# A change to a kernel

A Trainium2 kernel in raw Bass. Each change is traced through the code before it is run; then its result is given, and at the end why.

## The inputs

From the reference program:

~~~python
D_MODEL = 1024
BATCH = 1
SEQ = 256
DEPTH = 2
CONV_WIDTH = D_MODEL // 2
CONV_GROUPS = 8
CONV_K = 3
HEAD_DIM = 64
ATT_WIDTH = D_MODEL - CONV_WIDTH
ATT_HEADS = ATT_WIDTH // HEAD_DIM
IN_WIDTH = 3 * CONV_WIDTH + 3 * ATT_WIDTH
MOBA_BLOCK = 256
MOBA_TOPK = 3
QUERY_CHUNK = 32
ROPE_THETA = 10000.0
N_GROUPS = 4
EXPERTS_PER_GROUP = 4
N_EXPERTS = N_GROUPS * EXPERTS_PER_GROUP
TOP_K_IN_GROUP = 2
D_FF_EXPERT = D_MODEL // 4
EPS = 1e-6
NEG = -1e30
kernel_name = "hymba_conv_moba_hmoe_adaln"
_drawn_inputs = setup_inputs
def setup_inputs(seed: int = 0) -> dict:
    key = jax.random.key(seed)
    ks = jax.random.split(key, 24)
    f32 = jnp.float32
    D, L = D_MODEL, DEPTH
    def nrm(k, shape, s):
        return jax.random.normal(k, shape, f32) * s
    x = jax.random.normal(ks[0], (BATCH, SEQ, D), f32)
    c = jax.random.normal(ks[1], (BATCH, D), f32)
    offset = jax.random.randint(ks[2], (BATCH, 1), 0, 4096, dtype=jnp.int32)
    positions = offset + jnp.arange(SEQ, dtype=jnp.int32)[None, :]
    return {
        "x": x,
        "c": c,
        "positions": positions,
        "norm1_g": 1.0 + nrm(ks[3], (L, D), 0.02),
        "norm2_g": 1.0 + nrm(ks[4], (L, D), 0.02),
        "w_ada": nrm(ks[5], (L, D, 6 * D), 0.5 * D ** -0.5),
        "b_ada": nrm(ks[6], (L, 6 * D), 0.02),
        "w_in": nrm(ks[7], (L, D, IN_WIDTH), D ** -0.5),
        "conv_w": nrm(ks[8], (L, CONV_K, CONV_WIDTH), CONV_K ** -0.5),
        "q_norm_g": 1.0 + nrm(ks[9], (L, HEAD_DIM), 0.02),
        "k_norm_g": 1.0 + nrm(ks[10], (L, HEAD_DIM), 0.02),
        "conv_out_g": 1.0 + nrm(ks[11], (L, CONV_WIDTH), 0.02),
        "attn_out_g": 1.0 + nrm(ks[12], (L, ATT_WIDTH), 0.02),
        "w_out": nrm(ks[13], (L, D, D), D ** -0.5),
        "w_router_group": nrm(ks[14], (L, D, N_GROUPS), D ** -0.5),
        "b_router_group": nrm(ks[15], (L, N_GROUPS), 0.01),
        "w_router_expert": nrm(ks[16], (L, D, N_EXPERTS), D ** -0.5),
        "b_router_expert": nrm(ks[17], (L, N_EXPERTS), 0.01),
        "w_gate": nrm(ks[18], (L, N_EXPERTS, D, D_FF_EXPERT), D ** -0.5),
        "w_up": nrm(ks[19], (L, N_EXPERTS, D, D_FF_EXPERT), D ** -0.5),
        "w_down": nrm(ks[20], (L, N_EXPERTS, D_FF_EXPERT, D), D_FF_EXPERT ** -0.5),
    }
def setup_inputs(seed=0):
    import zlib
    import numpy as np
    out = dict(_drawn_inputs(seed))
    spreads = {}
    factors = {'norm1_g': 4.453,
     'norm2_g': 4.272,
     'q_norm_g': 8.0,
     'k_norm_g': 8.0,
     'conv_out_g': 6.026,
     'attn_out_g': 6.671,
     'b_router_group': 6.695,
     'b_router_expert': 8.0}
    for name, (base, spread) in spreads.items():
        noise = np.random.default_rng([zlib.crc32(name.encode()), seed]).standard_normal(out[name].shape)
        drawn = base * np.exp(spread * noise) if base else spread * noise
        out[name] = __import__('jax').numpy.asarray(drawn.astype(out[name].dtype))
    for name, factor in factors.items():
        out[name] = (out[name] * factor).astype(out[name].dtype)
    return out
~~~

## The kernel

This version passes the check below. Parts that the changes do not touch are left out, as marked.

~~~python
from contextlib import ExitStack
import concourse.bass as bass
import numpy as np
from concourse import mybir
ALU = mybir.AluOpType
ACT = mybir.ActivationFunctionType
AX = mybir.AxisListType
F32 = mybir.dt.float32
F32R = mybir.dt.float32r
I32 = mybir.dt.int32
P = 128
EPS = 1e-6
# ... lines 13 to 20 left out
RING = 6
RAW = 10
# ... lines 23 to 25 left out
def trunk(nc, x, c, positions, norm1_g, norm2_g, w_ada, b_ada, w_in, conv_w, q_norm_g, k_norm_g,
          conv_out_g, attn_out_g, w_out, w_rg, b_rg, w_re, b_re, w_gate, w_up, w_down, out):
    _, S, D = x.shape
    L = norm1_g.shape[0]
# ... lines 30 to 33 left out
    NE, _, F = w_gate.shape[1:]
# ... lines 35 to 37 left out
    T = S // P
    KD = D // P
# ... lines 40 to 43 left out
    NP = NE // 2
# ... lines 45 to 48 left out
    win_v = w_in.rearrange("l (k p) n -> l p k n", p=P)
# ... lines 50 to 55 left out
    with ExitStack() as ctx:
        def sb(name, shape, dt=F32):
            return ctx.enter_context(nc.sbuf_tensor(name, shape, dt))
        def sem(name):
            return ctx.enter_context(nc.semaphore(name))
        ps = ctx.enter_context(nc.psum_tensor("ps", [P, 8, 512], F32))
        raw = sb("raw", [P, RAW, 2048])
        whi = sb("whi", [P, RING, 1024], F32R)
        wlo = sb("wlo", [P, RING, 1024], F32R)
# ... lines 65 to 67 left out
        act_hi = sb("act_hi", [P, KD, S], F32R)
        act_lo = sb("act_lo", [P, KD, S], F32R)
        tokmaj = sb("tokmaj", [P, T, D])
# ... lines 71 to 80 left out
        ident = sb("ident", [P, P])
        ones = sb("ones", [P, P])
# ... lines 83 to 102 left out
        before = sb("before", [P, P])
# ... lines 104 to 108 left out
        logit4 = wflat[:, 2368:2368 + S]
# ... lines 110 to 122 left out
        xn_hi = act_hi[:, :, :].rearrange("p k s -> p (k s)").rearrange("p (t d) -> p t d", t=T)
        xn_lo = act_lo[:, :, :].rearrange("p k s -> p (k s)").rearrange("p (t d) -> p t d", t=T)
        hg = (qkT[:, :, :, :].rearrange("p w c s -> p (w c) s"),
              cbc[:, :, :, :].rearrange("p a c s -> p (a c) s"))
# ... lines 127 to 133 stand in the diff
        hidT = wflat[:, 1024:1536].rearrange("p (b k s) -> p b k s", b=2, k=2)
        r_land = qkT[:, :, :, :].rearrange("p w c s -> p (w c s)")
# ... lines 136 to 145 left out
        gqk_in = sem("gqk_in")
        rw_ready = sem("rw_ready")
# ... lines 148 to 153 stand in the diff
        gate_full = sem("gate_full")
        out_done = sem("out_done")
# ... lines 156 to 165 left out
        mod_ready = sem("mod_ready")
# ... lines 167 to 170 left out
        xn_ready = [sem(f"xn_ready{t}") for t in range(T)]
        xn_upper = sem("xn_upper")
        xT_done = sem("xT_done")
        hf_raw = sem("hf_raw")
# ... lines 175 to 231 left out
        scatter_done = sem("scatter_done")
# ... lines 233 to 249 left out
        chunks = [("A0", 0), ("A1", 0)]
# ... lines 251 to 253 left out
        steps_before = [sum(1 for kind, _ in chunks[:i] if kind != "G") for i in range(len(chunks))]
        chunk_units = [4 if kind in ("A0", "A1") else KD for kind, _ in chunks]
# ... lines 256 to 277 left out
        ring_slot, landed = {}, {}
        counts, pos = [0] * RAW, 0
        for unit in stream:
            if unit[0] == "x":
                continue
            r = pos % RAW
            counts[r] += 32 if unit[0] == "g" or unit[0] == "a" and unit[1] < 2 else 16
            ring_slot[unit], landed[unit] = r, counts[r]
            pos += 1
        block = ctx.enter_context(nc.Block())
        NPAR = 2 + 4 * L
        NLINES = 6
        @block.sync
        def _(sp):
            def load(unit):
                kind, l, i = unit
                r = ring_slot[unit]
                dst = raw[:, r, :]
                if kind == "a":
                    which, layer = chunks[l]
                    row = ada_v[layer, :, i, :]
                    if which in ("A0", "A1"):
                        c0 = 512 * int(which == "A1")
                        for j in range(2):
                            sp.dma_start(dst.rearrange("p (j v n) -> p j v n", j=2, v=2)[:, j, :, :],
                                         ada_v[layer, :, 2 * i + j, 0:2 * D].rearrange("p (v n) -> p v n", v=2)
                                         [:, :, c0:c0 + 512]).then_inc(raw_full[r], 16)
                        return
                    if which == "G":
                        src = row.rearrange("p (g n) -> p g n", g=2)[:, :, 2 * D:3 * D]
                        dst = dst.rearrange("p (g n) -> p g n", g=2)
                    else:
                        src = row[:, 0:2 * D] if which == "A" else row[:, 3 * D:5 * D]
# ... lines 311 to 319 stand in the diff
                                 wout_v[l, s, :, 2 * half:2 * half + 2, :]).then_inc(raw_full[r], 16)
                elif kind == "g":
                    e, h = i
                    parts = dst.rearrange("p (g k f) -> p g k f", g=2, k=4)
                    for g, w in enumerate((gate_v, up_v)):
                        sp.dma_start(parts[:, g, :, :], w[l, e, h]).then_inc(raw_full[r], 16)
                else:
                    sp.dma_start(dst.rearrange("p (k n) -> p k n", k=2), down_v[l, i]
                                 ).then_inc(raw_full[r], 16)
            def wait_free(unit):
                kind, l, i = unit
                if kind == "a":
                    sp.wait_ge(ada_used, units_before[l] + i + 1)
                elif kind == "w":
                    sp.wait_ge(lo_done, HALVES * l + 2 * i + 2)
                elif kind == "g":
                    sp.wait_ge(gu_used, 2 * (NP * l + i[0] // 2) + i[1] + 1)
                else:
                    sp.wait_ge(down_used, 2 * (NP * l + i // 2 + 1))
            def extra_loads(l):
                sp.wait_ge(over_known, l + 1)
                with sp.If(sp.value_load(over_i[0:1, l:l + 1], min_val=0, max_val=1) > 0):
                    sp.wait_ge(gu_used, 2 * NP * (l + 1))
                    for e in range(NE):
                        for part in range(3):
                            sp.wait_ge(x_used, 3 * NE * l + 3 * e + part)
                            if part < 2:
                                dst = stage.rearrange("p (g k f) -> p g k f", g=2, k=4)
                                for g, w in enumerate((gate_v, up_v)):
                                    sp.dma_start(dst[:, g, :, :], w[l, e, part]).then_inc(x_full, 16)
                            else:
                                sp.dma_start(stage.rearrange("p (k n) -> p k n", k=2), down_v[l, e]
                                             ).then_inc(x_full, 16)
                with sp.Else():
                    sp.sem_inc(x_full, X_LOADS)
            sp.dma_start(c_col[:, :], c.rearrange("a (p k) -> (a p) k", k=KD)).then_inc(c_landed, 16)
            holder = [None] * RAW
            for unit in stream:
                if unit[0] == "x":
                    extra_loads(unit[1])
                    continue
                r = ring_slot[unit]
                if holder[r] is not None:
                    wait_free(holder[r])
                holder[r] = unit
                load(unit)
            for t in range(T):
                sp.wait_ge(res_ready, T * (L - 1) + t + 1)
                sp.dma_start(out_v[:, t, :], res[:, t, :]).then_inc(out_done, 16)
            sp.wait_ge(out_done, 16 * T)
        @block.gpsimd
        def _(pool):
# ... lines 372 to 377 left out
            pool.memset(ident[:, :], 0.0).then_inc(pool_step, 1)
# ... lines 379 to 397 left out
            def load(dst, src):
                pool.dma_start(dst, src).then_inc(par_in, 16)
# ... lines 400 to 402 left out
            pool.wait_ge(mod_ready, 2)
# ... lines 404 to 406 left out
            for l in range(L):
                for w, dst in ((w_rg, rg_in), (w_re, re_in)):
                    rows = w[l].rearrange("(h p k) n -> h p (k n)", h=2, k=4)
                    for h in range(2):
                        load(dst[:, l, h, :], rows[h])
# ... lines 412 to 430 left out
        def _(act):
# ... lines 432 to 436 left out
            def lines(dst, src):
                act.dma_start(dst, src).then_inc(lines_in, 16)
# ... lines 439 to 444 left out
            lines(mix_rows[2 * L:5 * L, :], conv_w.rearrange("l r n -> (l r) n"))
            def split_half(l, i):
                n = HALVES * l + i
# ... lines 448 to 457 stand in the diff
                split_half(l, 2 * u)
                split_half(l, 2 * u + 1)
            def ada_out(kind, l):
                q = chunk_of[(kind, l)]
                act.wait_ge(ada_used, units_before[q + 1])
                if q > 0:
                    act.wait_ge(mod_sum, steps_before[q])
                if kind == "M":
                    act.wait_ge(gate_full, 16 * (l + 1))
                act.activation(mod_rows[:, :], ps[:, 6, :], ACT.Copy).then_inc(mod_evac, 1)
# ... lines 468 to 471 left out
            def norm_evac(m, banks):
                act.wait_ge(mod_ready, m + 2 if m > 0 else 1)
                for bank in banks:
                    act.wait_ge(xT_done, 4 * m + bank + 1)
                    for j in (2 * bank, 2 * bank + 1):
                        ins = act.activation(hf[:, j, :], ps[:, bank, (j % 2) * S:(j % 2 + 1) * S],
                                             ACT.Identity, scale=mod_t[:, m % 2, 1, j:j + 1],
                                             bias=mod_t[:, m % 2, 0, j:j + 1])
                    ins.then_inc(hf_act, 1)
# ... lines 481 to 485 left out
                           ACT.Copy).then_inc(crep_ready, 1)
            act.wait_ge(crep_ready, 3)
# ... lines 488 to 508 stand in the diff
                ins.then_inc(hf_act, 1)
            for l in range(L):
                n0 = HALVES * l
                m = 2 * l
                if l > 0:
                    act.activation(stat[:, 62:63], eps_col, ACT.Sqrt)
                    for t in range(T):
                        act.wait_ge(res_ready, T * (l - 1) + t + 1)
                        act.activation(tokmaj[:, t, :], res[:, t, :], ACT.Square, accum_out=stat[:, t:t + 1]
# ... lines 518 to 524 stand in the diff
                    bank = (4, 0)[w]
                    for t in range(T):
                        ins = act.activation(tokmaj[:, t, w * AW:(w + 1) * AW], ps[:, bank + t, :],
# ... lines 528 to 538 left out
                def pT_out(u):
                    act.wait_ge(pT_done, 4 * l + u + 1)
# ... lines 541 to 546 stand in the diff
                qk_out(1)
                split(l, 7)
# ... lines 549 to 552 left out
                act.activation(cb, ps[:, 2:4, :].rearrange("p a (b s) -> p (a b) s", s=S),
                               ACT.Copy).then_inc(proj_evac, 1)
                split(l, 8)
                split(l, 9)
                act.wait_ge(unit_used, n0 + 16)
                act.activation(cc, ps[:, 4:6, :].rearrange("p a (b s) -> p (a b) s", s=S),
                               ACT.Copy).then_inc(proj_evac, 1)
                split(l, 10)
                act.wait_ge(rw_ready, 1)
                for w in range(2):
                    act.wait_ge(qkT_done, 2 * l + w + 1)
                    bank = (0, 2)[w]
                    act.activation(qkT[:, w, :, :],
                                   ps[:, bank:bank + 2, :].rearrange("p a (b s) -> p (a b) s", s=S),
# ... lines 567 to 569 left out
                split(l, 11)
                split_half(l, 24)
                pT_out(0)
                pT_out(1)
                split_half(l, 25)
                exps(2)
                exps(3)
                split(l, 13)
                pT_out(2)
                pT_out(3)
                split_half(l, 28)
# ... lines 581 to 585 left out
                act.activation(cb[:, 0, :], ps[:, 7, S:2 * S], ACT.Sqrt, scale=1.0 / CW,
                               bias=eps_col).then_inc(croot, 1)
                split_half(l, 29)
# ... lines 589 to 591 left out
                ada_out("M", l)
# ... lines 593 to 608 left out
                act.activation(tokmaj[:, 0, :].rearrange("p (h k q) -> p h q k", h=2, k=4),
                               res[:, 0, :].rearrange("p (h q k) -> p h q k", h=2, k=4),
                               ACT.Copy, scale=stat[:, 0:1]).then_inc(xn_ready[0], 1)
                act.wait_ge(xn_ready[0], m + 1)
                act.activation(xn_hi[:, 0, :], tokmaj[:, 0, :], ACT.Copy).then_inc(xhi_ready, 1)
                root(m, 1)
                act.wait_ge(rstd_ready, T * l + 2)
                act.activation(tokmaj[:, 1, 512:D].rearrange("p (k q) -> p q k", k=4),
                               res[:, 1, 512:D].rearrange("p (q k) -> p q k", k=4),
                               ACT.Copy, scale=stat[:, 1:2]).then_inc(xn_upper, 1)
                act.wait_ge(mod_ready, m + 2)
                for pair, bank in ((1, 5), (3, 1)):
                    act.wait_ge(xT_done, 4 * m + pair + 1)
                    for j in (2 * pair, 2 * pair + 1):
                        ins = act.activation(hf[:, j, :], ps[:, bank, (j % 2) * S:(j % 2 + 1) * S],
# ... lines 624 to 626 left out
                act.wait_ge(xn_ready[1], m + 1)
                act.wait_ge(xn_upper, l + 1)
                act.activation(xn_hi[:, 1, :], tokmaj[:, 1, :], ACT.Copy).then_inc(xhi_ready, 1)
                act.wait_ge(rows_done, l + 1)
                act.activation(logit4, ps[:, 4, 0:S], ACT.Copy).then_inc(rows_ready, 1)
                if l + 1 < L:
                    ada_out("A", l + 1)
                def piece_out(q, g):
                    act.wait_ge(gather_done, 4 * (NQ * l + q) + g + 1)
                    bank = g if q == 0 else 1
                    for j in range(2):
                        k = 2 * g + j
                        ins = act.activation(hg[q % 2][:, k, :], ps[:, bank, j * S:(j + 1) * S], ACT.Identity,
# ... lines 640 to 646 left out
                for a in range(4):
                    act.wait_ge(selT_done, 4 * l + a + 1)
                    act.activation(selT[:, 4 * a:4 * a + 4, :],
                                   ps[:, 4 + a, :].rearrange("p (b s) -> p b s", s=P), ACT.Copy
                                   ).then_inc(selT_ready, 1)
                def y_high(p):
                    for n in range(2):
                        act.wait_ge(yg_ready, 2 * (NP * l + p) + n + 1)
# ... lines 655 to 669 stand in the diff
                    act.wait_ge(gu_used, 2 * E + 2)
                    if p >= 2:
# ... lines 672 to 677 left out
                        act.wait_ge(down_used, 2 * (E - 1))
                    act.activation(hidT[:, p % 2, :, :], ps[:, 0, 0:2 * P].rearrange("p (k s) -> p k s", k=2),
# ... lines 680 to 686 stand in the diff
                    for k in range(KD):
                        ins = act.activation(hfx[:, k, :], ps[:, k // 2, (k % 2) * S:(k % 2 + 1) * S],
# ... lines 689 to 702 left out
        def _(dve):
# ... lines 704 to 713 left out
            def split_half(l, i):
                n = HALVES * l + i
                dve.wait_ge(hi_done, n + 1)
                dve.tensor_tensor(wlo[:, slot(n), :],
                                  raw[:, ring_slot[("w", l, i // 2)], (i % 2) * 1024:(i % 2 + 1) * 1024],
                                  whi[:, slot(n), :].bitcast(F32), ALU.subtract).then_inc(lo_done, 1)
            def split(l, u):
                split_half(l, 2 * u)
                split_half(l, 2 * u + 1)
            def square_sum(t, cols, out):
                return dve.tensor_tensor_reduce(out=tokmaj[:, t, cols], in0=res[:, t, cols], in1=res[:, t, cols],
                                                scale=1.0, scalar=0.0, op0=ALU.mult, op1=ALU.add,
                                                accum_out=out)
            def token_scale(m, t):
                dve.wait_ge(rstd_root, T * m + t + 1)
                link(dve.reciprocal(stat[:, t:t + 1], stat[:, 2 + t:3 + t]))
                dst, src = tokmaj[:, t, :], res[:, t, :]
                if m % 2:
                    dst = dst.rearrange("p (h k q) -> p h q k", h=2, k=4)
                    src = src.rearrange("p (h q k) -> p h q k", h=2, k=4)
                dve.tensor_scalar(dst, src, stat[:, t:t + 1], None, ALU.mult).then_inc(xn_ready[t], 1)
# ... lines 735 to 765 left out
            dve.tensor_tensor(r_sum[:, :], ident[:, 0:NR], ident[:, 32:32 + NR], ALU.add).then_inc(rsum_ready, 1)
            for i in (2, 3):
                dve.wait_ge(rsum_ready, i - 1)
                dve.tensor_tensor(r_sum[:, :], r_sum[:, :], ident[:, 32 * i:32 * i + NR], ALU.add
# ... lines 770 to 777 left out
            def first_modulation(a):
# ... lines 779 to 783 left out
                dve.scalar_tensor_tensor(out=mod_t[:, 0, 1, ks], in0=mod_t[:, 0, 1, ks], scalar=1.0,
                                         in1=mod_col[:, 0, ks, 6 * L], op0=ALU.add, op1=ALU.mult
                                         ).then_inc(mod_ready, 1)
            def modulation(kind, l):
                h = 0 if kind == "A" else 1
                step = steps_before[chunk_of[(kind, l)]]
                dve.wait_ge(mod_sum, step + 1)
# ... lines 791 to 794 left out
                dve.wait_ge(mod_read, step + 1)
                dve.scalar_tensor_tensor(out=mod_t[:, h, 1, :], in0=mod_t[:, h, 1, :], scalar=1.0,
                                         in1=mod_col[:, h, :, (6 + h) * L + l], op0=ALU.add, op1=ALU.mult
                                         ).then_inc(mod_ready, 1)
# ... lines 799 to 803 left out
            def activation_parts(l, banks):
                for bank in banks:
                    dve.wait_ge(hf_act, 6 * l + bank + 1)
                    js = slice(2 * bank, 2 * bank + 2)
                    link(dve.tensor_copy(act_hi[:, js, :], hf[:, js, :]))
                    dve.tensor_tensor(act_lo[:, js, :], hf[:, js, :], act_hi[:, js, :].bitcast(F32),
                                      ALU.subtract).then_inc(act_ready, 1)
            first_modulation(0)
# ... lines 812 to 821 stand in the diff
                    for t in range(T):
# ... lines 823 to 829 stand in the diff
                    dve.wait_ge(crep_ready, 4)
                for w in range(2):
                    for s in range(2):
                        for half in range(2):
                            hs = slice(half * HH, half * HH + HH)
                            ins = dve.tensor_tensor(
# ... lines 836 to 841 stand in the diff
                    cols = slice(w * AW, (w + 1) * AW)
                    squares = wflat[:, w * 1024:(w + 1) * 1024]
                    link(dve.tensor_tensor(squares.rearrange("p (t d) -> p t d", t=T), tokmaj[:, :, cols],
                                           tokmaj[:, :, cols], ALU.mult))
# ... lines 846 to 849 left out
                split(l, 6)
                head_squares(1)
                split(l, 7)
                dve.wait_ge(qk_root, l + 1)
                link(dve.reciprocal(stat[:, 4:36], stat[:, 4:36]))
                for t in range(T):
                    qk = tokmaj[:, t, :].rearrange("p (h d) -> p h d", d=HD)
# ... lines 857 to 859 left out
                    for s in range(2):
                        for w in range(2):
                            ins = dve.tensor_tensor(
                                parts[s][:, w * AW:(w + 1) * AW].rearrange("p (h d) -> p h d", d=HD),
                                tokmaj[:, t, w * AW:(w + 1) * AW].rearrange("p (h d) -> p h d", d=HD),
# ... lines 865 to 867 left out
                    q4 = tokmaj[:, t, :].rearrange("p (h a d) -> p h a d", a=2, d=HH)
# ... lines 869 to 872 left out
                    split(l, 8 + t)
                split(l, 10)
# ... lines 875 to 972 left out
                dve.tensor_scalar(tokmaj[:, 1, 0:512].rearrange("p (k q) -> p q k", k=4),
                                  res[:, 1, 0:512].rearrange("p (q k) -> p q k", k=4),
                                  stat[:, 1:2], None, ALU.mult).then_inc(xn_ready[1], 1)
                dve.wait_ge(mod_ready, m + 2)
                for pair, bank in ((0, 4), (2, 0)):
                    dve.wait_ge(xT_done, 4 * m + pair + 1)
# ... lines 979 to 1059 left out
                def y_parts(p):
# ... lines 1061 to 1065 left out
                        dve.tensor_tensor(y_f[:, cols], ps[:, 2 + n, :], gates[:, 1, cols], ALU.mult
                                          ).then_inc(yg_ready, 1)
# ... lines 1068 to 1082 stand in the diff
                                             in0=ps[:, 0, F:2 * F].rearrange("p (q k) -> p q k", k=2),
                                             scalar=cw[:, p:p + 1],
                                             in1=sil[:, p % 2, :].rearrange("p (q k) -> p q k", k=2),
                                             op0=ALU.mult, op1=ALU.mult
# ... lines 1087 to 1093 stand in the diff
                    return dve.tensor_tensor(row, row, ps[:, 4 + 2 * t:6 + 2 * t, :], ALU.add)
                dve.wait_ge(over_known, l + 1)
# ... lines 1096 to 1123 left out
        def _(pe):
            def ada_acc(kind, l, ks):
                q = chunk_of[(kind, l)]
                if ks[0] == 0 and q > 0:
                    pe.wait_ge(mod_evac, steps_before[q])
                    before_q = sum(1 for name, _ in chunks[:q] if name == "G")
                    if before_q:
                        pe.wait_ge(gate_row_ready, before_q)
                for k in ks:
                    unit = ("a", q, k)
                    pe.wait_ge(raw_full[ring_slot[unit]], landed[unit])
                    for i in range(4):
                        row = 2 * k + i // 2 if q < 2 else k
                        ins = pe.matmul(ps[32 * i:32 * i + 32, 6, :], c_rep[:, row, :],
                                        raw[:, ring_slot[unit], i * 512:(i + 1) * 512],
                                        start=(k == 0), stop=(k == chunk_units[q] - 1), skip_group_check=True)
                    ins.then_inc(ada_used, 1)
            def first_cols(a):
                pe.wait_ge(mod_evac, a + 1)
                if a > 0:
                    pe.wait_ge(mod_read, a)
                for j in range(4):
                    ins = pe.matmul(ps[:, 7, 2 * j:2 * j + 2], mod_rows[:, j * P:(j + 1) * P], rowsel2[:, :],
                                    start=True, stop=True)
                ins.then_inc(mod_sum, 1)
            def ada_cols(kind, l):
# ... lines 1150 to 1152 left out
                    pe.wait_ge(mod_read, steps_before[q])
                for j in range(4):
# ... lines 1155 to 1160 stand in the diff
                    for pair, bank in enumerate(banks):
                        if m % 2 and t == T - 1 and pair == 2:
                            pe.wait_ge(xn_upper, m // 2 + 1)
                        for j in (2 * pair, 2 * pair + 1):
                            ins = pe.transpose(ps[:, bank, (j % 2) * S + t * P:(j % 2) * S + (t + 1) * P],
                                               tokmaj[:, t, j * P:(j + 1) * P], ident[:, :])
                        if t == T - 1:
                            ins.then_inc(xT_done, 1)
            acts = (act_hi, act_lo)
            def wait_half(l, i):
# ... lines 1171 to 1179 stand in the diff
            pe.wait_ge(crep_ready, 2)
            ada_acc("A0", 0, range(0, 1))
            pe.wait_ge(lines_in, 16 * NLINES)
            for h in range(2):
                for k in range(KD):
# ... lines 1185 to 1187 left out
                    pe.transpose(ps[:, 4, c0:c0 + 8 * L], rows, ident[0:8 * L, 0:8 * L])
            for j in range(KC):
                c0 = 16 * L * KD + 5 * L * j
# ... lines 1191 to 1212 stand in the diff
                                    ins = pe.matmul(ps[:, bank + j // 2, (j % 2) * S:(j % 2 + 1) * S],
                                                    w[pw][:, kk * 512 + j * P:kk * 512 + (j + 1) * P],
                                                    acts[pa][:, k, :], start=(k == 0 and p == 0 and j % 2 == 0),
                                                    stop=(k == KD - 1 and p == 2), skip_group_check=True)
                        else:
                            for t in range(T):
                                for p, (pa, pw) in enumerate(PASSES):
                                    ins = pe.matmul(ps[:, bank + t, :], acts[pa][:, k, t * P:(t + 1) * P],
                                                    w[pw][:, kk * 512:(kk + 1) * 512],
                                                    start=(k == 0 and p == 0), stop=(k == KD - 1 and p == 2))
                    ins.then_inc(unit_used, 1)
                for u in range(6):
                    i, part = u % 3, u // 3
                    if l == 0 and i == 2 and part == 0:
                        pe.wait_ge(hf_raw, 1)
                    elif i == 2 and part == 0:
                        pe.wait_ge(act_ready, 4 * l + 4)
                    for half in range(2):
                        if i == 0:
                            pe.wait_ge(act_ready, 4 * l + 2 * part + half + 1)
# ... lines 1233 to 1240 stand in the diff
                    for cpair in range(H // 2):
                        for t in range(T):
                            a0 = (cpair % 2) * S + t * P
                            ins = pe.transpose(ps[:, bank + cpair // 2, a0:a0 + P],
                                               tokmaj[:, t, w * AW + cpair * P:w * AW + (cpair + 1) * P],
                                               ident[:, :])
# ... lines 1247 to 1250 left out
                def scores(u):
                    for h, bank, _ in heads(u):
                        rows = slice((h % 2) * HD, (h % 2) * HD + HD)
                        for t in range(T):
                            cols = slice(0, P) if t == 0 else slice(P, 384)
                            ins = pe.matmul(ps[:, bank, cols], qkT[rows, 0, h // 2, t * P:(t + 1) * P],
                                            qkT[rows, 1, h // 2, 0:(t + 1) * P], start=True, stop=True)
                    ins.then_inc(scores_done, 1)
                def probs_T(u):
                    pe.wait_ge(exp_done, 4 * l + u + 1)
                    for h, bank, p in heads(u):
                        for q in range(3):
                            ins = pe.transpose(ps[:, bank, q * P:(q + 1) * P], p[:, q * P:(q + 1) * P],
                                               ident[:, :])
# ... lines 1265 to 1276 left out
                for half in range(4):
                    in_half(12 + half, 4, 2 * half, True)
                ada_acc("G", l, range(0, 4))
# ... lines 1280 to 1282 left out
                ada_acc("G", l, range(4, 8))
# ... lines 1284 to 1311 left out
                def out_half(s, half, t, ns):
                    w = wait_half(l, 24 + 4 * s + half)
# ... lines 1314 to 1342 left out
                for half in range(4):
                    out_half(1, half, 1, (1,)).then_inc(unit_used, 1)
# ... lines 1345 to 1381 left out
                def gather(q, g):
                    if q > 0:
                        pe.wait_ge(hg_ready, 4 * (NQ * l + q) + g)
                    bank = g if q == 0 else 1
                    for j in range(2):
                        k = 2 * g + j
                        for t in range(T):
                            for part in range(2):
                                ins = pe.matmul(ps[:, bank, j * S:(j + 1) * S], xn[part][:, t, k * P:(k + 1) * P],
                                                sel[:, t, 256 * q:256 * (q + 1)], start=(t == 0 and part == 0),
                                                stop=(t == T - 1 and part == 1))
                    ins.then_inc(gather_done, 1)
                def gate_up(p, h):
# ... lines 1395 to 1398 left out
                    for i in range(2):
                        unit = ("g", l, (2 * p + i, h))
                        pe.wait_ge(raw_full[ring_slot[unit]], landed[unit])
                        ws.append(raw[:, ring_slot[unit], :].rearrange("p (g k f) -> p g k f", g=2, k=4))
                    for kk in range(4):
                        k = 4 * h + kk
                        if p % 2 == 0 and kk % 2 == 0:
                            pe.wait_ge(hg_ready, 4 * (NQ * l + p // 2) + k // 2 + 1)
                        for i in range(2):
                            c0 = (p % 2) * P + i * SLOTS
                            ins = pe.matmul(ps[i * SLOTS:(i + 1) * SLOTS, 0, :], hg[p // 2 % 2][:, k, c0:c0 + SLOTS],
                                            ws[i][:, :, kk, :], start=(k == 0), stop=(k == KD - 1),
                                            skip_group_check=True)
                    ins.then_inc(gu_used, 1)
                def hid_transpose(p):
                    E = NP * l + p
                    pe.wait_ge(hid_ready, E + 1)
                    for kk in range(2):
                        ins = pe.transpose(ps[:, 0, kk * P:(kk + 1) * P], hid[:, p % 2, kk * P:(kk + 1) * P], ident[:, :])
                    ins.then_inc(hidT_done, 1)
                def down(p):
# ... lines 1420 to 1422 left out
                    for i in range(2):
                        unit = ("d", l, 2 * p + i)
                        pe.wait_ge(raw_full[ring_slot[unit]], landed[unit])
                        ws.append(raw[:, ring_slot[unit], :])
                    for n in range(2):
                        if p > 0:
                            pe.wait_ge(yg_ready, 2 * (E - 1) + n + 1)
                        for kk in range(2):
                            for i in range(2):
                                c0 = kk * D + n * 512
                                ins = pe.matmul(ps[i * SLOTS:(i + 1) * SLOTS, 2 + n, :],
                                                hidT[:, p % 2, kk, i * SLOTS:(i + 1) * SLOTS], ws[i][:, c0:c0 + 512],
                                                start=(kk == 0), stop=(kk == 1), skip_group_check=True)
                        ins.then_inc(down_used, 1)
                def scatter(p, ns=(0, 1)):
# ... lines 1438 to 1453 stand in the diff
                for g in range(4):
                    gather(0, g)
# ... lines 1456 to 1458 left out
                if l + 1 < L:
                    pe.wait_ge(mod_ready, m + 3)
                pe.wait_ge(over_known, l + 1)
                for p in range(NP):
                    for t in range(T):
                        i = 2 * p + t
                        ins = pe.transpose(ps[:, 4 + i // 4, (i % 4) * P:(i % 4 + 1) * P],
                                           sel[:, t, p * P:(p + 1) * P].bitcast(F32), ident[:, :])
# ... lines 1467 to 1475 left out
                for p in range(NP - 1):
# ... lines 1477 to 1484 left out
                    if p >= 2:
                        scatter(p - 2)
# ... lines 1487 to 1491 left out
                gate_up(NP - 1, 1)
                scatter(NP - 3, (0,))
# ... lines 1494 to 1502 stand in the diff
                        for t in range(T):
                            c0 = (k % 2) * S + t * P
                            ins = pe.transpose(ps[:, k // 2, c0:c0 + P], tokmaj[:, t, k * P:(k + 1) * P], ident[:, :])
# ... lines 1506 to 1508 left out
                    for e in range(NE):
                        loads = X_LOADS * l + 16 * 5 * e
                        for half in range(2):
                            pe.wait_ge(x_full, loads + 32 * (half + 1))
                            w = stage.rearrange("p (g k f) -> p g k f", g=2, k=4)
                            for kk in range(4):
                                k = 4 * half + kk
                                for t in range(T):
                                    ins = pe.matmul(ps[:, t, :], hfx[:, k, t * P:(t + 1) * P], w[:, :, kk, :],
# ... lines 1518 to 1520 left out
                        for t in range(T):
                            for kk in range(2):
                                c0 = (2 * t + kk) * P
                                ins = pe.transpose(ps[:, 2, c0:c0 + P], hid[:, t, kk::2], ident[:, :])
# ... lines 1525 to 1527 left out
                        for t in range(T):
                            for kk in range(2):
                                for n in range(2):
                                    c0 = kk * D + n * 512
                                    ins = pe.matmul(ps[:, 4 + 2 * t + n, :], hidT_x[:, t, kk, :], stage[:, c0:c0 + 512],
# ... lines 1533 to 1538 stand in the diff
                    pe.sem_inc(x_hidT, NE)
_INS = ["x", "c", "positions", "norm1_g", "norm2_g", "w_ada", "b_ada", "w_in", "conv_w", "q_norm_g",
        "k_norm_g", "conv_out_g", "attn_out_g", "w_out", "w_router_group", "b_router_group",
        "w_router_expert", "b_router_expert", "w_gate", "w_up", "w_down"]
def kernel(**inputs):
# ... lines 1544 to 1552 left out
    shape = tuple(inputs["x"].shape)
# ... lines 1554 to 1557 left out
~~~

## The check

Each version is built for the chip and then run in the instruction-level simulator with its race detector on. The run must end, and the outputs must be finite and agree with the reference within bounds. A version can fail by a data race, a semaphore race, a deadlock, NaN or inf, wrong values, a read of memory that it has not written, or a refusal by the build. The simulator fills memory that was never written with NaN and refuses most reads of bytes that still belong to an earlier tile.

## Change 1, to the kernel above

~~~diff
--- before.py
+++ after.py
@@ -127,7 +127,7 @@
         sel = whi[:, 0:2, :]
         selT = wlo[:, 0:2, :].rearrange("p a (b s) -> p (a b) s", s=P)
         y_pair = (whi[:, 2, :], wlo[:, 2, :])
-        y_last = tuple(a[:, 0:4, :].rearrange("p k s -> p (k s)") for a in (act_hi, act_lo))
+        y_spare = (whi[:, 5, :], wlo[:, 5, :])
         y_f = v_sb[:, :, :].rearrange("p t d -> p (t d)")
         sil = wflat[:, 0:2 * F].rearrange("p (b f) -> p b f", b=2)
         hid = wflat[:, 2 * F:4 * F].rearrange("p (b f) -> p b f", b=2)
@@ -148,6 +148,7 @@
         lines_in = sem("lines_in")
         lines_T = sem("lines_T")
         raw_full = [sem(f"raw_full{r}") for r in range(RAW)]
+        w_rest = sem("w_rest")
         gate_bias = sem("gate_bias")
         gate_row_ready = sem("gate_row_ready")
         gate_out = sem("gate_out")
@@ -311,9 +312,11 @@
                     sp.dma_start(dst, src).then_inc(raw_full[r], 16)
                 elif kind == "w" and i < 12:
                     blk, half = in_unit(i)
-                    sp.dma_start(dst.rearrange("p (k n) -> p k n", k=4),
-                                 win_v[l, :, 4 * half:4 * half + 4, blk * 512:(blk + 1) * 512]
-                                 ).then_inc(raw_full[r], 16)
+                    step = 2 if unit == ("w", 0, 0) else 4
+                    for k0 in range(0, 4, step):
+                        sp.dma_start(dst.rearrange("p (k n) -> p k n", k=4)[:, k0:k0 + step, :],
+                                     win_v[l, :, 4 * half + k0:4 * half + k0 + step, blk * 512:(blk + 1) * 512]
+                                     ).then_inc(w_rest if k0 else raw_full[r], 16)
                 elif kind == "w":
                     s, half = (i - 12) // 2, i % 2
                     sp.dma_start(dst.rearrange("p (k n) -> p k n", k=2),
@@ -448,10 +451,14 @@
                 unit = ("w", l, i // 2)
                 r = ring_slot[unit]
                 act.wait_ge(raw_full[r], landed[unit])
+                if n == 1:
+                    act.wait_ge(w_rest, 16)
                 if n >= RING:
                     act.wait_ge(unit_used, n - RING + 1)
                 if l > 0 and i < RING and slot(n) < 3:
                     act.wait_ge(scatter_done, (NP + 1) * l)
+                elif l > 0 and i == 2:
+                    act.wait_ge(scatter_done, (NP + 1) * l - 2)
                 act.activation(whi[:, slot(n), :], raw[:, r, (i % 2) * 1024:(i % 2 + 1) * 1024], ACT.Copy
                                ).then_inc(hi_done, 1)
             def split(l, u):
@@ -488,21 +495,22 @@
             act.activation(sincos[:, :, :, :], ang[:, 0:2, :, :], ACT.Sin).then_inc(crep_ready, 1)
             for t in range(T):
                 root(0, t)
+            ada_out("A0", 0)
+            split_half(0, 0)
+            norm_evac(0, range(2))
+            split_half(0, 1)
+            split(0, 1)
             for bank in (2, 3):
                 act.wait_ge(xT_done, bank + 1)
                 ins = act.activation(hf[:, 2 * bank:2 * bank + 2, :],
                                      ps[:, bank, :].rearrange("p (j s) -> p j s", j=2), ACT.Copy)
             ins.then_inc(hf_raw, 1)
-            ada_out("A0", 0)
-            split_half(0, 0)
-            norm_evac(0, range(2))
-            split_half(0, 1)
-            for u in range(1, 5):
-                split(0, u)
+            split(0, 2)
             ada_out("A1", 0)
-            act.wait_ge(mod_ready, 2)
-            act.wait_ge(hf_raw, 1)
             for bank in (2, 3):
+                split_half(0, 4 + bank)
+                act.wait_ge(mod_ready, 2)
+                act.wait_ge(hf_raw, 1)
                 for j in (2 * bank, 2 * bank + 1):
                     ins = act.activation(hf[:, j, :], hf[:, j, :], ACT.Identity, scale=mod_t[:, 0, 1, j:j + 1],
                                          bias=mod_t[:, 0, 0, j:j + 1])
@@ -518,7 +526,7 @@
                                        ).then_inc(rstd_sum, 1)
                         root(m, t)
                     norm_evac(m, range(4))
-                    for i in range(3, 10):
+                    for i in range(3, 8):
                         split_half(l, i)
                 def qk_out(w):
                     act.wait_ge(unit_used, n0 + 8 + 2 * w)
@@ -541,6 +549,7 @@
                     b0 = PAIR_BANK[u]
                     act.activation(work[:, u // 2, 2 * (u % 2):2 * (u % 2) + 2, :], ps[:, b0:b0 + 2, 0:384],
                                    ACT.Copy).then_inc(pT_ready, 1)
+                split(l, 4)
                 split(l, 5)
                 qk_out(0)
                 split(l, 6)
@@ -655,15 +664,12 @@
                         if n == 0 and p > 0 and p != NP - 2:
                             act.wait_ge(scatter_done, (NP + 1) * l + p - int(p == NP - 1))
                         cols = slice(n * 512, (n + 1) * 512)
-                        y_hi = (y_last if p == NP - 2 else y_pair)[0]
+                        y_hi = (y_spare if p == NP - 2 else y_pair)[0]
                         act.activation(y_hi[:, cols], y_f[:, cols], ACT.Copy).then_inc(yhi_ready, 1)
                 for p in range(NP):
                     E = NP * l + p
                     q = p // 2 + 1
                     if p == NP - 1:
-                        if l + 1 < L:
-                            for i in range(3):
-                                split_half(l + 1, i)
                         y_high(p - 1)
                     if q < NQ:
                         piece_out(q, 2 * (p % 2))
@@ -680,7 +686,11 @@
                                    ACT.Copy).then_inc(hidT_ready, 1)
                     if 0 < p < NP - 1:
                         y_high(p - 1)
+                if l + 1 < L:
+                    split(l + 1, 0)
                 y_high(NP - 1)
+                if l + 1 < L:
+                    split_half(l + 1, 2)
                 act.wait_ge(over_known, l + 1)
                 with act.If(act.value_load(over_i[0:1, l:l + 1], min_val=0, max_val=1) > 0):
                     act.wait_ge(x_in, l + 1)
@@ -812,10 +822,12 @@
             split_half(0, 0)
             activation_parts(0, range(2))
             split_half(0, 1)
-            for u in range(1, 5):
+            for u in range(1, 3):
                 split(0, u)
             first_modulation(1)
-            activation_parts(0, range(2, 4))
+            for bank in (2, 3):
+                split_half(0, 4 + bank)
+                activation_parts(0, range(bank, bank + 1))
             for l in range(L):
                 n0 = HALVES * l
                 if l > 0:
@@ -823,7 +835,7 @@
                         token_scale(2 * l, t)
                 if l > 0:
                     activation_parts(l, range(4))
-                    for i in range(3, 10):
+                    for i in range(3, 8):
                         split_half(l, i)
                 if l == 0:
                     dve.wait_ge(gqk_in, 32)
@@ -836,6 +848,7 @@
                                 trig[:, s, :, w, hs], sincos[:, 1 - s, :, :],
                                 g_qk[:, l, w, hs].unsqueeze(1).to_broadcast([P, T, HH]), ALU.mult)
                 link(ins)
+                split(l, 4)
                 split(l, 5)
                 def head_squares(w):
                     dve.wait_ge(proj_evac, 5 * l + 1 + w)
@@ -1068,15 +1081,12 @@
                     for n in range(2):
                         dve.wait_ge(yhi_ready, 2 * (NP * l + p) + n + 1)
                         cols = slice(n * 512, (n + 1) * 512)
-                        y_hi, y_lo = y_last if p == NP - 2 else y_pair
+                        y_hi, y_lo = y_spare if p == NP - 2 else y_pair
                         dve.tensor_tensor(y_lo[:, cols], y_f[:, cols], y_hi[:, cols].bitcast(F32), ALU.subtract
                                           ).then_inc(ylo_ready, 1)
                 for p in range(NP):
                     E = NP * l + p
                     if p == NP - 1:
-                        if l + 1 < L:
-                            for i in range(3):
-                                split_half(l + 1, i)
                         y_parts(p - 1)
                     dve.wait_ge(sil_done, E + 1)
                     dve.scalar_tensor_tensor(out=hid[:, p % 2, :].rearrange("p (k q) -> p q k", k=2),
@@ -1087,7 +1097,11 @@
                                              ).then_inc(hid_ready, 1)
                     if 0 < p < NP - 1:
                         y_parts(p - 1)
+                if l + 1 < L:
+                    split(l + 1, 0)
                 y_parts(NP - 1)
+                if l + 1 < L:
+                    split_half(l + 1, 2)
                 def moe_row(t):
                     dve.wait_ge(scatter_done, (NP + 1) * l + NP + t)
                     row = res[:, t, :].rearrange("p (a b) -> p a b", a=2)
@@ -1155,6 +1169,18 @@
                     rows = mod_rows[:, j * P:(j + 1) * P] if kind == "A" else mod_rows[:, j::4]
                     ins = pe.matmul(ps[:, 7, 4 * j:4 * j + 4], rows, rowsel[:, :], start=True, stop=True)
                 ins.then_inc(mod_sum, 1)
+            def spin(bank, n):
+                for _ in range(n):
+                    pe.matmul(ps[:, bank, 0:P], ident[:, :], ones[:, :], start=True, stop=True)
+            def first_transposes(banks):
+                for t in range(T):
+                    pe.wait_ge(xn_ready[t], 1)
+                    for bank in banks:
+                        for j in (2 * bank, 2 * bank + 1):
+                            ins = pe.transpose(ps[:, bank, (j % 2) * S + t * P:(j % 2) * S + (t + 1) * P],
+                                               tokmaj[:, t, j * P:(j + 1) * P], ident[:, :])
+                        if t == T - 1:
+                            ins.then_inc(xT_done, 1)
             def transposes(m, banks=(0, 1, 2, 3)):
                 for t in range(T):
                     pe.wait_ge(xn_ready[t], m + 1)
@@ -1171,9 +1197,6 @@
                 n = HALVES * l + i
                 pe.wait_ge(lo_done, n + 1)
                 return whi[:, slot(n), :], wlo[:, slot(n), :]
-            def spin(bank, n):
-                for _ in range(n):
-                    pe.matmul(ps[:, bank, 0:P], ident[:, :], ones[:, :], start=True, stop=True)
             pe.wait_ge(const_ready, 2)
             spin(5, 20)
             pe.wait_ge(rowsel_ready, 1)
@@ -1191,22 +1214,24 @@
                 ins = pe.transpose(ps[:, 4, c0:c0 + 5 * L], mix_rows[:, j * P:(j + 1) * P],
                                    ident[0:5 * L, 0:5 * L])
             ins.then_inc(lines_T, 1)
-            ada_acc("A0", 0, range(1, 2))
-            spin(5, 4)
-            transposes(0)
-            ada_acc("A0", 0, range(2, 4))
+            ada_acc("A0", 0, range(1, 3))
+            first_transposes((0, 1))
+            ada_acc("A0", 0, range(3, 4))
             first_cols(0)
-            spin(5, 12)
+            first_transposes((2, 3))
+            spin(5, 6)
             for l in range(L):
                 n0 = HALVES * l
                 if l > 0:
+                    spin(1, 11)
                     transposes(2 * l)
+                    spin(5, 4)
                 def in_half(n, bank, k0, by_channel):
                     w = wait_half(l, n)
                     for kk in range(2):
-                        if n == 4 and l == 0 and kk == 1:
-                            first_cols(1)
                         k = k0 + kk
+                        if l == 0 and n == 4 and kk == 1:
+                            ada_acc("A1", 0, range(2, 4))
                         if by_channel:
                             for j in range(KC):
                                 for p, (pa, pw) in enumerate(PASSES):
@@ -1233,8 +1258,10 @@
                         elif i == 1 and part == 0 and half == 0:
                             pe.wait_ge(act_ready, 4 * l + 2)
                         in_half(2 * u + half, (4, 0, 2)[i], 4 * part + 2 * half, i == 2)
-                    if l == 0 and u < 2:
-                        ada_acc("A1", 0, range(2 * u, 2 * u + 2))
+                        if l == 0 and u == 2 and half == 0:
+                            first_cols(1)
+                    if l == 0 and u == 1:
+                        ada_acc("A1", 0, range(0, 2))
                 def qk_transposes(w):
                     bank = (0, 2)[w]
                     pe.wait_ge(proj_evac, 5 * l + 2 + w)
@@ -1438,16 +1465,18 @@
                     E = NP * l + p
                     if p == 0:
                         pe.wait_ge(selT_ready, 4 * (l + 1))
-                    ys = y_last if p == NP - 2 else y_pair
-                    for n in ns:
+                    ys = y_spare if p == NP - 2 else y_pair
+                    order = [(n, t) for n in ns for t in range(T)]
+                    if p == NP - 1:
+                        order = [(n, t) for t in range(T) for n in ns]
+                    for n, t in order:
                         pe.wait_ge(ylo_ready, 2 * E + n + 1)
-                        for t in range(T):
-                            for part in range(2):
-                                ins = pe.matmul(ps[:, 4 + 2 * t + n, :], selT[:, 2 * p + t, :],
-                                                ys[part][:, n * 512:(n + 1) * 512],
-                                                start=(p == 0 and part == 0), stop=(p == NP - 1 and part == 1))
-                            if n == 1 and (t == T - 1 or p == NP - 1):
-                                ins.then_inc(scatter_done, 1)
+                        for part in range(2):
+                            ins = pe.matmul(ps[:, 4 + 2 * t + n, :], selT[:, 2 * p + t, :],
+                                            ys[part][:, n * 512:(n + 1) * 512],
+                                            start=(p == 0 and part == 0), stop=(p == NP - 1 and part == 1))
+                        if n == 1 and (t == T - 1 or p == NP - 1):
+                            ins.then_inc(scatter_done, 1)
                 pe.wait_ge(xlo_ready, T * (l + 1))
                 pe.wait_ge(hf_dve, 2 * (l + 1))
                 pe.wait_ge(sel_ready, NQ * l + 1)
@@ -1494,9 +1523,9 @@
                 hid_transpose(NP - 1)
                 scatter(NP - 3, (1,))
                 down(NP - 1)
-                scatter(NP - 2)
                 pe.wait_ge(over_known, l + 1)
                 with pe.If(pe.value_load(over_i[0:1, l:l + 1], min_val=0, max_val=1) > 0):
+                    scatter(NP - 2)
                     scatter(NP - 1)
                     pe.wait_ge(yg_ready, 2 * NP * (l + 1))
                     for k in range(KD):
@@ -1533,6 +1562,7 @@
                                                     start=(e == 0 and kk == 0), stop=(e == NE - 1 and kk == 1))
                         ins.then_inc(x_used, 1)
                 with pe.Else():
+                    scatter(NP - 2)
                     scatter(NP - 1)
                     pe.sem_inc(x_in, 1)
                     pe.sem_inc(x_used, 3 * NE)
~~~

### Trace

1. Hunks in order.
- `y_last` (act_hi/act_lo, k 0:4) becomes `y_spare` (whi/wlo slot 5).
- New semaphore `w_rest`.
- SP splits the load of ("w",0,0) into two DMAs.
- ACT `split_half` gains a `w_rest` wait at n == 1 and a `scatter_done` wait at i == 2.
- ACT start: A0 evacuation and some splits move before the raw copy of banks 2 and 3; the last two banks are interleaved with halves 6 and 7.
- Range 3..9 shrinks to 3..7, with `split(l, 4)` later, on ACT and DVE.
- y parts for p = NP-2 use `y_spare`. Next-layer halves 0, 1 move after the p loop, and half 2 moves after y(NP-1).
- PE: `first_transposes`, `spin` moved up, spins on banks 1 and 5, A1 accumulation (bank 6) and `first_cols(1)` (bank 7) moved.
- `scatter` order changes for p = NP-1, and `scatter(NP-2)` moves into both branches.

2. Split load. For ("w",0,0), step = 2 and k0 = 0, 2. The first DMA fills raw columns 0:1024 and adds 16 to `raw_full[r]`; the second fills 1024:2048 and adds 16 to `w_rest`. `counts` adds 16, matching one increment. Half 0 reads 0:1024, and half 1 waits `w_rest` 16. DVE reads raw after `hi_done` n+1, so it inherits that wait. Reuse of the raw slot waits `lo_done` 2, which is after both DMAs landed. Each semaphore has one DMA in flight here, so the Trainium skill's DMA warning about two transfers sharing a count does not apply.

3. Which slot is half 32? There are 24 input halves and 8 output halves (24 + 4s + half, up to 31), so HALVES = 32, and NP = 8. The `slot` line is left out. The old code ran halves 0..2 of the next layer before y(6); had any slot been below 3, it would have waited `scatter_done` 9 before its own y work, a hang. In a cyclic ring of six this places them in 3, 4, 5, so half 34 is in slot 5, which is `y_spare`.

4. Does `y_spare` collide? y(6) is written at p = 7 in layer 0. Slot 5 last held half 28, read by `out_half(1, 0, ...)`. The MoE input depends on those products, so the reads are past. In layer 1 slot 5 last held half 58, also finished before the MoE. After y(6), half 34 is written by ACT: `act.wait_ge(scatter_done, (NP + 1) * l - 2)` gives 7 for l = 1. Scatters 0..6 increment once each, so 7 means scatter 6 is complete. DVE writes wlo slot 5 only after that `hi_done`. The operand kinds (F32R, 1024 wide) equal those of slot 2.

5. Cycle around the layer end?
- ACT, after p = 7: halves 32 and 33 (slots 3, 4; `unit_used` 27 and 28, both past), then y_high(7) needing `yg_ready` 15, 16.
- DVE: the same halves first, then y_parts(7).
- PE: down(7) waits `hidT_ready`, given by ACT inside its loop before these splits. Next comes `over_known`, already awaited earlier on PE, then scatter(6).
- scatter(6) needs `ylo_ready` 13, 14, produced at the start of p = 7. It yields count 7, so half 34 proceeds, and DVE follows.

The weights come through raw. The old code needed the same units at an earlier point, and unit 1 was not released by half 2 then either. If down(7)'s weights waited on unit 0 being released, both engines still release it without down(7). No cycle.

6. Scatter order. For p = 7 the (n, t) order is (0,0),(1,0),(0,1),(1,1), into banks 4, 5, 6, 7. Increments at n == 1 give 8 after banks 4 and 5, and 9 after banks 6 and 7. `moe_row(t)` waits 8 + t and reads 4+2t:6+2t; DVE reads banks 4, 5 while PE writes 6, 7, so no bank is shared. For p = 5 the one-element `ns` calls keep one increment. Each branch calls scatter(6) then scatter(7), so the counts agree. y_high(7) still waits 6 for slot 2, whose last reader is scatter 5.

7. First layer, PE against ACT. PE: A0 k = 1, 2; transposes of banks 0, 1 (`xT_done` 1, 2); A0 k = 3 (`ada_used` 4); `first_cols(0)` waits `mod_evac` 1; then banks 2, 3 (`xT_done` 3, 4). ACT: `ada_out("A0", 0)` needs only `ada_used` 4; half 0; norm_evac needs `mod_ready` 1 and `xT_done` 1, 2; halves 1..3; raw copy at `xT_done` 3, 4; `hf_raw`. Nothing PE needs sits behind something PE must still do. tokmaj stays intact until `qk_out(0)`, which waits for `unit_used` 8, after all the transposes.

8. PE u = 0: halves 0 and 1 into banks 4, 5 with `act_ready` 1, 2. u = 1: banks 0, 1 after `act_ready` 2, so norm_evac has read both. Then A1 k = 0, 1 into bank 6 (`mod_evac` 1). u = 2 waits `hf_raw`, so banks 2, 3 are copied. In half 4, A1 k = 2, 3 comes between kk = 0 and 1, in another bank, giving `ada_used` 8. Half 4 needs `lo_done` 5, from `split(0, 2)`, which precedes `ada_out("A1", 0)` on ACT. `first_cols(1)` then waits `mod_evac` 2 and `mod_read` 1; both arrive without half 5. DVE runs halves 2..5 before `first_modulation(1)`, matching ACT.

9. Could raw starve half 4? w unit 2 would have to reuse a slot held by A1 unit 2 or 3. The exact `stream` is left out. Ten ring positions can hold four A0, four A1 and two w units, so with at most these ahead of it unit 2 lands on an unused slot or a released A0 slot.

10. Halves 6 and 7: `4 + bank` gives 6, 7; `unit_used` 1, 2 are reached. The `hf_act` increment lies in the bank loop, giving 3 and 4; DVE waits bank+1 = 3, 4. PE half 6 needs `act_ready` 3, half 7 needs 4. Halves 8 and 9 then come from `split(l, 4)` on both engines, so every half is split once, in order. In layer 1, halves 3..7 then 8..11 also leave no gap; the trig work on DVE between them waits on nothing later.

11. Spins. `spin(1, 11)` in layer 1 writes bank 1 with no wait. Its last normal readers are the q = 3 piece evacuations; PE waited for all four `hg_ready` counts before gate_up(6) finished. In the extra path banks 0, 1 feed hid, whose transposes PE ran later. `spin(5, 4)` writes bank 5, read by `moe_row(0)`: transposes wait `xn_ready` for both rows, and those come from res after moe_row. The next writer is PE itself with start set. `spin(5, 6)` replaces a longer spin on that bank. Operands `ident` and `ones` are initialised before `const_ready`.

12. The former act_hi/act_lo use for y disappears, so next-layer activation parts have fewer readers to respect. One extra semaphore is small.

13. No fault is found. The riskiest access is half 34 overwriting `y_spare` in slot 5; `act.wait_ge(scatter_done, (NP + 1) * l - 2)` closes it. The unseen `slot` and `stream` lines leave a little doubt. The forecast is a pass.

Verdict before the run: it passes the check (chance of passing: 87 in 100).

### Result

The version passed the check. It also gave the right result on a Trainium2 chip.

## Why change 1 passed

A near version failed with a semaphore race:

~~~text
SemaphoreRace: Activation (I-877) waits for semaphore $112 raw_full4 >= 16, which can be met by SP (I-61) (incremented it to 16) and also by SP (I-62) (incremented it to 32): on hardware the wait may pass after either.
~~~

From that version to this one:

~~~diff
--- before.py
+++ after.py
@@ -149,4 +149,5 @@
         lines_T = sem("lines_T")
         raw_full = [sem(f"raw_full{r}") for r in range(RAW)]
+        w_rest = sem("w_rest")
         gate_bias = sem("gate_bias")
         gate_row_ready = sem("gate_row_ready")
@@ -282,6 +283,5 @@
                 continue
             r = pos % RAW
-            pieces = 2 if unit[0] == "g" or unit[0] == "a" and unit[1] < 2 or unit == ("w", 0, 0) else 1
-            counts[r] += 16 * pieces
+            counts[r] += 32 if unit[0] == "g" or unit[0] == "a" and unit[1] < 2 else 16
             ring_slot[unit], landed[unit] = r, counts[r]
             pos += 1
@@ -317,5 +317,5 @@
                         sp.dma_start(dst.rearrange("p (k n) -> p k n", k=4)[:, k0:k0 + step, :],
                                      win_v[l, :, 4 * half + k0:4 * half + k0 + step, blk * 512:(blk + 1) * 512]
-                                     ).then_inc(raw_full[r], 16)
+                                     ).then_inc(w_rest if k0 else raw_full[r], 16)
                 elif kind == "w":
                     s, half = (i - 12) // 2, i % 2
@@ -451,5 +451,7 @@
                 unit = ("w", l, i // 2)
                 r = ring_slot[unit]
-                act.wait_ge(raw_full[r], landed[unit] - 16 * int(n == 0))
+                act.wait_ge(raw_full[r], landed[unit])
+                if n == 1:
+                    act.wait_ge(w_rest, 16)
                 if n >= RING:
                     act.wait_ge(unit_used, n - RING + 1)
~~~

The delicate place is the split load of `("w", 0, 0)`. ACT's half 0 may start once columns 0:1024 have landed, while the second DMA is still in flight. Here the second piece counts elsewhere: `.then_inc(w_rest if k0 else raw_full[r], 16)`. The wait `act.wait_ge(raw_full[r], landed[unit])` therefore has one DMA that can meet its 16, and half 1 adds `act.wait_ge(w_rest, 16)`. DVE follows through `hi_done`, and raw-slot reuse through `lo_done` 2.

The near version sent both DMAs to `raw_full[r]`, set `landed` to 32 and waited `landed[unit] - 16 * int(n == 0)`, which is 16. The message shows exactly this: Activation (I-877) waits `raw_full4 >= 16`, and SP's I-61 or I-62 can meet it; these are likely the two pieces of this load.

The rule is in the message and in the DMA skill page: each DMA adds 16 in parts from separate engines, completion is not FIFO per issuing engine, and only the full count proves landing when no other DMA in flight shares the semaphore. By that page, ACT on the chip could have read stale columns in the near version; not run.

The other risk, half 34 overwriting `y_spare`, is held by `act.wait_ge(scatter_done, (NP + 1) * l - 2)`, which is 7 for layer 1: scatters 0 to 6 done.

The trace in hindsight. The forecast was right. Step 2 decided the split load, noting one DMA in flight per semaphore, and step 4 decided `y_spare`. Step 13 ranked the slot 5 reuse as riskiest.

Step 8's "both arrive without half 5" holds only for PE's products: ACT's `split(0, 2)` performs halves 4 and 5 before `ada_out("A1", 0)` raises `mod_evac` to 2. This makes no cycle, since half 5 needs no `unit_used`.

Steps 3, 4 and 5 rest on the left-out `slot` line; step 9 rests on the left-out `stream` and is partly a guess. The pass settles their doubts about a hang or a slot clash for this build. The chip run gave the right result too.

To carry over. When one load is split into two DMAs so that a consumer can start on the first piece, check that the early wait's semaphore receives nothing from the second DMA, unless that increment is ordered after the wait or after the first DMA's increments, and that each later reader of the second piece waits for it directly or through a chain.
